# A change to a kernel

A Trainium2 kernel in raw Bass. Each change is traced through the code before it is run; then its result is given, and at the end why.

## The inputs

From the reference program:

~~~python
D_MODEL = 1024
BATCH = 1
SEQ = 256
DEPTH = 2
HEAD_DIM = 64
ROPE_THETA = 10000.0
NORM_EPS = 1e-6
QUERY_BLOCK = 128
A_Q_HEADS = 8
A_KV_HEADS = 2
A_WINDOW = 128
B_HEADS = 8
C_HEADS = 8
C_PATTERNS = ((128, 1), (512, 4), (2048, 16))
D_HEADS = 8
MOBA_BLOCK = 256
MOBA_TOPK = 3
MOBA_Q_CHUNK = 16
PEER_HEADS = 8
PEER_N_KEYS = 128
PEER_N_EXPERTS = PEER_N_KEYS * PEER_N_KEYS
PEER_TOPK = 16
PEER_D_KEY = 256
PEER_TOKEN_CHUNK = 128
N_EVEN = (DEPTH + 1) // 2
N_ODD = DEPTH // 2
AB_IN = (A_Q_HEADS + 2 * A_KV_HEADS + 3 * B_HEADS) * HEAD_DIM
AB_OUT = (A_Q_HEADS + B_HEADS) * HEAD_DIM
CD_IN = 3 * (C_HEADS + D_HEADS) * HEAD_DIM
CD_OUT = (C_HEADS + D_HEADS) * HEAD_DIM
kernel_name = 'hybrid_swa_stick_dilated_moba_peer'
_drawn_inputs = setup_inputs
def setup_inputs(seed: int = 0) -> dict:
    key = jax.random.key(seed)
    ks = jax.random.split(key, 21)
    D = D_MODEL
    def nrm(k, shape, scale):
        return jax.random.normal(k, shape, jnp.float32) * scale
    return {
        'x': nrm(ks[0], (BATCH, SEQ, D), 1.0),
        'c': nrm(ks[1], (BATCH, D), 1.0),
        'ada_w': nrm(ks[2], (DEPTH, D, 6 * D), 0.5 * D ** -0.5),
        'ada_b': nrm(ks[3], (DEPTH, 6 * D), 0.02),
        'norm_mix_g': 1.0 + nrm(ks[4], (DEPTH, D), 0.02),
        'norm_ffn_g': 1.0 + nrm(ks[5], (DEPTH, D), 0.02),
        'w_in_ab': nrm(ks[6], (N_EVEN, D, AB_IN), D ** -0.5),
        'w_out_ab': nrm(ks[7], (N_EVEN, AB_OUT, D), AB_OUT ** -0.5),
        'sinks_a': nrm(ks[8], (N_EVEN, A_Q_HEADS), 1.0),
        'qnorm_a': 1.0 + nrm(ks[9], (N_EVEN, HEAD_DIM), 0.02),
        'knorm_a': 1.0 + nrm(ks[10], (N_EVEN, HEAD_DIM), 0.02),
        'w_in_cd': nrm(ks[11], (N_ODD, D, CD_IN), D ** -0.5),
        'w_out_cd': nrm(ks[12], (N_ODD, CD_OUT, D), CD_OUT ** -0.5),
        'qnorm_c': 1.0 + nrm(ks[13], (N_ODD, HEAD_DIM), 0.02),
        'knorm_c': 1.0 + nrm(ks[14], (N_ODD, HEAD_DIM), 0.02),
        'qnorm_d': 1.0 + nrm(ks[15], (N_ODD, HEAD_DIM), 0.02),
        'knorm_d': 1.0 + nrm(ks[16], (N_ODD, HEAD_DIM), 0.02),
        'peer_wq': nrm(ks[17], (DEPTH, D, PEER_HEADS * PEER_D_KEY), D ** -0.5),
        'peer_subkeys': nrm(ks[18], (DEPTH, 2, PEER_N_KEYS, PEER_D_KEY // 2), (PEER_D_KEY // 2) ** -0.5),
        'peer_u': nrm(ks[19], (DEPTH, PEER_N_EXPERTS, D), D ** -0.5),
        'peer_v': nrm(ks[20], (DEPTH, PEER_N_EXPERTS, D), 1.0),
    }
def setup_inputs(seed=0):
    import zlib
    import numpy as np
    out = dict(_drawn_inputs(seed))
    spreads = {}
    factors = {'norm_mix_g': 2.89,
     'sinks_a': 4.446,
     'qnorm_a': 6.495,
     'knorm_a': 5.92,
     'qnorm_c': 8.0,
     'knorm_c': 8.0,
     'qnorm_d': 8.0,
     'knorm_d': 8.0}
    for name, (base, spread) in spreads.items():
        noise = np.random.default_rng([zlib.crc32(name.encode()), seed]).standard_normal(out[name].shape)
        drawn = base * np.exp(spread * noise) if base else spread * noise
        out[name] = jnp.asarray(drawn.astype(out[name].dtype))
    for name, factor in factors.items():
        out[name] = (out[name] * factor).astype(out[name].dtype)
    return out
~~~

## The kernel

This version passes the check below. Parts that the changes do not touch are left out, as marked.

~~~python
import numpy as np
from contextlib import ExitStack
import concourse.bass as bass
from concourse import mybir
F32 = mybir.dt.float32
F32R = mybir.dt.float32r
U32 = mybir.dt.uint32
ALU = mybir.AluOpType
ACT = mybir.ActivationFunctionType
AX = mybir.AxisListType.X
P = 128
T = 256
TILES = T // P
D = 1024
KC = D // P
HD = 64
NH = 8
LAYERS = 2
EPS = 1e-6
BIG = 1e30
SCALE = HD ** -0.5
TRI = 3 * P
NKEYS = 128
PHEADS = 8
TOPK = 16
NE = NKEYS * NKEYS
ROUTES = PHEADS * TOPK
U_STEP = 8
V_STEP = 4
V_PLAIN = 32
RING = 4
CONST = {}
# ... lines 33 to 38 left out
CONST_N = _at
def constants():
    c = np.zeros((P, CONST_N), np.float32)
    def put(name, a):
        c[:, CONST[name][0]:CONST[name][1]] = a
# ... lines 44 to 67 left out
def spread(a, axis, n):
    a = a.unsqueeze(axis)
    shape = list(a.shape)
    shape[axis] = n
    return a.to_broadcast(shape)
def trunk_kernel(nc, x, c, ada_w, ada_b, norm_mix_g, norm_ffn_g, w_in_ab, w_out_ab, sinks_a, qnorm_a,
# ... lines 74 to 76 left out
    with ctx:
        base = (nc.sbuf_base + 31) // 32 * 32
        KB = 1024
        def at(name, kb, shape, dt=F32):
            return nc.alloc_sbuf_tensor_at(name, [P] + shape, dt, offset=base + int(kb * KB))
        W = at("W", 0, [NKEYS, T])
# ... lines 83 to 86 left out
        qk_T = [at(f"qk_T{n}", 64 + 4 * n, [4, T]) for n in range(4)]
# ... lines 88 to 91 left out
        pT = at("pT", 28, [4, TRI])
        e_abs = at("e_abs", 34, [4, TRI])
        wq = at("wq", 0, [KC, 2048])
        wq_hi = [at(f"wq_hi{n}", 96 + 8 * n, [KC, 2 * P], F32R) for n in range(2)]
        wq_lo = [at(f"wq_lo{n}", 112 + 8 * n, [KC, 2 * P], F32R) for n in range(2)]
        hf = at("hf", 72, [TILES, D])
        qryT = at("qryT", 80, [2 * PHEADS, T])
        xs = at("xs", 128, [TILES, D])
        mod = at("mod", 136, [6, D])
        cst = at("cst", 160, [CONST_N])
        hT = at("hT", 172, [KC, T])
# ... lines 103 to 109 left out
        g_mix = at("g_mix", 188, [D])
        g_ffn = at("g_ffn", 136, [D])
# ... lines 112 to 114 left out
        S = at("S", 112, [TILES * PHEADS, 2, NKEYS])
# ... lines 116 to 129 left out
        yg = at("yg", 180, [TILES, D])
# ... lines 131 to 134 left out
        subk_T = at("subk_T", 202, [2, P])
# ... lines 136 to 138 left out
        stat = at("stat", 207.625, [8])
# ... lines 140 to 149 left out
        ps = ctx.enter_context(nc.psum_tensor("ps", [P, 8, 512], F32))
        x_keep = nc.dram_tensor("x_keep", [TILES, P, D], F32, kind="Internal").ap()
        gate_keep = nc.dram_tensor("gate_keep", [1, D], F32, kind="Internal").ap()
        def sem(name):
            return ctx.enter_context(nc.semaphore(name))
        def k_(name):
            a, b = CONST[name]
            return cst[:, a:b]
        cst_in, x_in, out_sem = sem("tables_in"), sem("x_in"), sem("out_done")
        layer_done = sem("layer_done")
        COUNTS = dict(
# ... lines 161 to 164 left out
            ada_sum=12, mix_T=4, proj=10, qk_turned=4, scores=4, p_turned=4, y=4, w_out_mult=2, subk_turned=1,
            ffn_T=4, qry=8, S_mult=8, u_mult=NKEYS + 4, routes_turned=1, gate_mult=T // 4 + 4,
            v_mult=NKEYS + 4, v_all=1,
            acc_zero=1, ada_1_used=3 * KC + 2, ada_used=12, mix_norm=2, ssq=1, roped=2, masked=4, p_ready=2, softplus=2, log_w=2, max=2, mixed=2, ffn_norm=2,
            x_read=1, ffn_lo=4, wq_lo=6, u_turned=NKEYS + RING, route_step=0, gate_in=1, routed=1, gated=T // 4 + 4,
            hot_dve=T // 4 + 4, cols_dve=T // 16, dve_held=0, zeros=1, v_lo=NKEYS + RING,
            c_exp=1, ada_done=12, mix_rms=1, hT=4, proj_out=10, qk_rms=1, qk_T=4, ln_done=2, pT=4, exp=2, y_out=4,
            subk_T=1, ffn_rms=1, ffn_hi=4, wq_hi=8, qry_out=8, S_out=8, u_gelu=NKEYS // 2 + 4, u_hi=NKEYS, act_held=0,
            hot_act=T // 4 + 4, cols_act=T // 16, gap=T // 16, gate_exp=1, routes_T=1, v_hi=NKEYS,
            acc_1_zero=3, wq_lo_pool=2,
            u_lo=NKEYS + 4, hot_pool=T // 4 + 4, cols_pool=T // 16, pool_held=0)
        SEMS = {n: sem(n) for n in COUNTS}
        def w_in(l, n):
            return (w_in_cd_sb if l else w_in_ab_sb)[n][:, :, :]
        def acc(l, n):
            return acc_1[:, n, :] if l else acc_a[:, n, :] if n < 4 else acc_b[:, n - 4, :]
        def ada_bank(l, n):
            return 4 + n % 4 if l == 0 and n >= 4 else n % 4
        def ada_buf(n):
            buf = [n % 3 if n < 4 else 1 + n % 2 for n in range(12)]
            before = [m for m in range(n) if buf[m] == buf[n]]
            return buf[n], len(before), before[-1] if before else None
        def s(name):
            return SEMS[name]
        def after(name, l, count):
            return SEMS[name], count + COUNTS[name] * l if l else count
        chain = {n: sem(f"{n}_step") for n in ("dve", "act", "pool")}
        steps = {n: 0 for n in chain}
        def link(eng, name, ins):
            steps[name] += 1
            ins.then_inc(chain[name], 1)
            eng.wait_ge(chain[name], steps[name])
# ... lines 197 to 199 left out
        SETS = [[(0, 512), (512, 256), (1792, 512), (768, 512), (1280, 512)],
                [(0, 512), (512, 512), (1536, 512), (2048, 512), (1024, 512), (2560, 512)]]
        TOKEN_SETS = [3, 6]
        GROUPS = [2 * TOKEN_SETS[0] + 4, 2 * TOKEN_SETS[1]]
        NORMS = [[(0, 0, 8, 0), (1, 0, 2, 1)],
                 [(0, 0, 8, 0), (1, 0, 8, 1), (2, 0, 8, 2), (3, 0, 8, 3)]]
        def perm(a):
            return a.rearrange("t (q c j) -> t c q j", q=4, c=KC)
        uv = peer_u.rearrange("l (g i j) (q d) -> l q j i g d", g=4, i=32, q=4)
        vv = peer_v.rearrange("l (i j) d -> l j i d", j=NKEYS)
        QT = [[(qk_T[0], qk_T[1]), (qk_T[2], qk_T[3])]] * 2
        def v_at(l, q, i):
            if l == 0:
                return (1, P + HD * q) if q < 2 else (2, HD * (4 * (q - 2) + i))
            return (4 if q < 2 else 5, HD * (4 * (q % 2) + i))
        def pick(R, half, dst):
            eq = cand[:, :, :]
            R(nc.vector.tensor_tensor(eq, spread(topf[:, 2, :], 2, TOPK), spread(iota[:, 0:TOPK], 1, TOPK),
                                      ALU.is_equal))
            R(nc.vector.tensor_tensor(eq, eq, spread(topf[:, half, :], 1, TOPK), ALU.mult))
            R(nc.vector.tensor_reduce(dst, eq, AX, ALU.add))
# ... lines 221 to 223 left out
            def load_ada(n):
                buf, _, last = ada_buf(n)
                if last is not None:
                    sp.wait_ge(*after("ada_used", 0, last + 1))
                sp.dma_start(ada[buf][:, :, :],
                             ada_w[0].rearrange("(p c) n -> p c n", c=KC)[:, :, 512 * n:512 * n + 512]
                             ).then_inc(s(f"ada_in{buf}"), 16)
# ... lines 231 to 242 left out
                def load_w_in(n, l=l):
                    a, m = SETS[l][n]
                    sp.dma_start(w_in(l, n), w_in_l[l].rearrange("(p c) n -> p c n", c=KC)[:, :, a:a + m]
                                 ).then_inc(s(f"w_in{n}"), 16)
# ... lines 247 to 292 left out
                def load_v(blk, b):
                    sp.wait_ge(*after("v_lo", l, blk + 1))
                    sp.dma_start(ring[b][:, :], vv[l, bass.ds(blk, 1)].rearrange("a i d -> (a i) d")
                                 ).then_inc(s(f"v_in{b}"), 16)
# ... lines 297 to 300 left out
                    def load_bias(third):
                        sp.wait_ge(*after("acc_1_zero", 0, third + 1))
                        sp.dma_start(acc_1[0:1, 4 * third:4 * third + 4, :],
                                     ada_b[1:2, 2048 * third:2048 * third + 2048].rearrange("a (m d) -> a m d", m=4)
                                     ).then_inc(s(f"ada_1_b{third}"), 16)
# ... lines 306 to 329 left out
        def _(pe):
            mm, tr = nc.tensor.matmul, nc.tensor.transpose
            pe.wait_ge(cst_in, 32)
            for l in range(LAYERS):
                pe.wait_ge(*after("cst_in", l, 16))
                def ada_sums(n0, n1):
                    for n in range(n0, n1):
                        if l == 0:
                            pe.wait_ge(*after("ada_used", 0, n + 1))
                        if n >= 4:
                            pe.wait_ge(*after("ada_done", l, n - 3))
                        mm(ps[:, ada_bank(l, n), :], k_("neg_ones"), acc(l, n), start=True, stop=True
                           ).then_inc(s("ada_sum"), 1)
# ... lines 343 to 382 left out
                def q_of(q, i):
                    e = 64 * (i % 2)
                    return (QT[l][q // 2][0][e:e + 64, 2 * (q % 2) + i // 2, :],
                            QT[l][q // 2][1][e:e + 64, 2 * (q % 2) + i // 2 if (l, q // 2) != (0, 0) else q % 2, :])
                def scores(q):
                    if q:
                        pe.wait_ge(*after("masked", l, q))
                    for i in range(4):
                        qq, kk = q_of(q, i)
                        if l == 0 and q >= 2:
                            mm(ps[:, i, 0:T], kk[:, 0:P], qq, start=True, stop=True)
                            last = mm(ps[:, i, T:TRI], kk[:, P:T], qq[:, P:T], start=True, stop=True)
                        else:
                            mm(ps[:, i, 0:P], qq[:, 0:P], kk[:, 0:P], start=True, stop=True)
                            last = mm(ps[:, i, P:TRI], qq[:, P:T], kk, start=True, stop=True)
                    last.then_inc(s("scores"), 1)
                def turn_p(q):
                    buf = sc[q % 2]
                    if q:
                        pe.wait_ge(*after("y_out", l, q))
                    if l == 0 and q >= 2:
                        pe.wait_ge(*after("softplus", l, q - 1))
# ... lines 405 to 416 left out
                def times_v(q):
                    pe.wait_ge(*after("pT", l, q + 1))
                    for i in range(4):
                        e = 64 * (i % 2)
                        buf, col = v_at(l, q, i)
                        v = tok[buf]
                        mm(ps[e:e + 64, 4 + i // 2, 0:T], v[:, 0, col:col + HD], pT[:, i, 0:T], start=True, stop=False)
                        last = mm(ps[e:e + 64, 4 + i // 2, P:T], v[:, 1, col:col + HD], pT[:, i, T:TRI],
                                  start=False, stop=True)
                    last.then_inc(s("y"), 1)
                pe.wait_ge(*after("qk_T", l, 2 * len(NORMS[l])))
                scores(0)
                scores(1)
                for q in range(4):
                    turn_p(q)
                    if q < 2:
                        scores(q + 2)
                    times_v(q)
                pe.wait_ge(*after("y_out", l, 4))
                if l == 0:
                    ada_sums(4, 6)
                pe.wait_ge(*after("w_out", l, 16))
                for t in range(TILES):
                    for half in range(2):
                        for k in range(KC):
                            last = mm(ps[:, 2 * t + half, :], yT[:, k, P * t:P * t + P],
                                      w_out[:, k, 512 * half:512 * half + 512], start=k == 0, stop=k == KC - 1)
                    last.then_inc(s("w_out_mult"), 1)
                if l == 0:
                    ada_sums(6, 12)
                pe.wait_ge(*after("ada_done", l, 12))
                pe.wait_ge(*after("subk", l, 16))
                for a in range(2):
                    last = tr(ps[:, 4, P * a:P * a + P], subk[:, a, :], ident[:, :])
                last.then_inc(s("subk_turned"), 1)
                for t in range(TILES):
                    pe.wait_ge(*after("ffn_norm", l, t + 1))
                    for half in range(2):
                        if t:
# ... lines 456 to 460 left out
                for g in range(PHEADS):
                    if g >= 4:
                        pe.wait_ge(*after("qry_out", l, g - 3))
                    pe.wait_ge(*after("wq_hi", l, g + 1))
                    pe.wait_ge(*(after("wq_lo_pool", l, g + 1) if g < 2 else after("wq_lo", l, g - 1)))
                    for j in range(2):
# ... lines 467 to 472 left out
                    last.then_inc(s("qry"), 1)
                pe.wait_ge(*after("qry_out", l, PHEADS))
                pe.wait_ge(*after("subk_T", l, 1))
                for n in range(8):
                    t, g = n // 4, n % 4
                    if n >= 4:
                        pe.wait_ge(*after("S_out", l, n - 3))
                    for j in range(4):
                        last = mm(ps[:, 4 + n % 4, P * j:P * j + P], qryT[:, 4 * g + j, P * t:P * t + P],
# ... lines 482 to 519 left out
                with pe.Fori(0, NKEYS // V_STEP) as it:
                    for b in range(V_STEP):
                        pe.wait_ge(*after("v_hi", l, it * V_STEP + (b + 1)))
                        pe.wait_ge(*after("v_lo", l, it * V_STEP + (b + 1 + RING)))
                        for w, v in ((w_hi[b], hi[b]), (w_lo[b], hi[b]), (w_hi[b], lo[b % 2])):
                            for g in range(4):
# ... lines 526 to 533 left out
        def _(dve):
            V = nc.vector
            L = lambda ins: link(dve, "dve", ins)
            for l in range(LAYERS):
                if l:
                    dve.wait_ge(layer_done, l)
                def ada_products(n0, n1):
                    for n in range(n0, n1):
                        buf, use, _ = ada_buf(n)
                        dve.wait_ge(*after(f"ada_in{buf}", 0, 16 * (use + 1)))
                        for k in range(KC):
                            ins = V.scalar_tensor_tensor(acc(0, n), ada[buf][:, k, :], silu[:, k:k + 1], acc(0, n),
                                                         ALU.mult, ALU.add)
                            if k < KC - 1:
                                L(ins)
                        ins.then_inc(s("ada_used"), 1)
                if l == 0:
                    V.memset(acc_a[:, :, :], 0.0)
                    V.memset(acc_b[:, :, :], 0.0).then_inc(s("acc_zero"), 1)
                    dve.wait_ge(*after("c_exp", 0, 1))
                    L(V.tensor_scalar(cond[:, 2, :], cond[:, 1, :], 1.0, None, ALU.add))
                    L(V.reciprocal(cond[:, 3, :], cond[:, 2, :]))
                    L(V.tensor_tensor(silu[:, :], cond[:, 3, :], cond[:, 0, :], ALU.mult))
                    dve.wait_ge(*after("ada_b", 0, 32))
                    ada_products(0, 4)
                    dve.wait_ge(cst_in, 32)
                    dve.wait_ge(x_in, 16)
                dve.wait_ge(*after("ada_done", l, 4))
                def norm(gain, gain_in, scale, shift, mid, add, done, rms):
                    dve.wait_ge(*after(gain_in, l, 16))
                    L(V.scalar_tensor_tensor(gain[:, :], mod[:, scale, :], 1.0, gain[:, :], ALU.add, ALU.mult))
                    dve.wait_ge(*after(rms, l, 1))
                    L(V.reciprocal(stat[:, 4:6], stat[:, 2:4]))
                    for t in range(TILES):
                        L(V.scalar_tensor_tensor(mid[:, t, :], xs[:, t, :], stat[:, 4 + t:5 + t], gain[:, :],
                                                 ALU.mult, ALU.mult))
                        add(t, mod[:, shift, :]).then_inc(done, 1)
                def add_mix(t, shift):
                    return V.tensor_tensor(h[:, t, :], h[:, t, :], shift, ALU.add)
                def add_ffn(t, shift):
                    return V.tensor_tensor(hf[:, t, :].rearrange("p (c q j) -> p q c j", c=KC, q=4),
                                           yg[:, t, :].rearrange("p (q c j) -> p q c j", c=KC, q=4),
                                           shift.rearrange("p (q c j) -> p q c j", c=KC, q=4), ALU.add)
                norm(g_mix, "g_mix", 1, 0, h, add_mix, s("mix_norm"), "mix_rms")
                if l == 0:
                    ada_products(4, 6)
                else:
                    dve.wait_ge(*after("ada_sum", l, 12))
                dve.wait_ge(*after("proj", l, 4))
                dve.wait_ge(*after("gains", l, 16 * (3 if l == 0 else 4)))
# ... lines 584 to 594 left out
                for pair in range(len(NORMS[l]) // 2):
                    norms = [(n, *NORMS[l][n]) for n in (2 * pair, 2 * pair + 1)]
                    for n, b, c0, heads, _ in norms:
                        dve.wait_ge(*after("proj_out", l, 2 * n + 2))
                        xv = tok[b][:, :, c0:c0 + heads * HD]
                        sq = turned[0][:, :, 0:heads * HD]
# ... lines 601 to 606 left out
                    if l == 0:
                        ada_products(6, 7)
                    dve.wait_ge(*after("qk_rms", l, pair + 1))
                    c1 = 32 * pair + (20 if l == 0 else 32)
                    L(V.reciprocal(ssq[:, 1, 32 * pair:c1], ssq[:, 1, 32 * pair:c1]))
# ... lines 612 to 634 left out
                def mask_scores(q):
                    buf, top = sc[q % 2], smax[q % 2]
                    dve.wait_ge(*after("scores", l, q + 1))
                    if q >= 2:
                        dve.wait_ge(*after("p_turned", l, q - 1))
                    if l == 0 and q >= 2:
                        dve.wait_ge(*after("ln_done", l, q - 1))
                        V.scalar_tensor_tensor(buf[:, :, :], ps[:, 0:4, 0:TRI], 0.0, e_abs[:, :, :],
                                               ALU.max, ALU.add).then_inc(s("masked"), 1)
                        dve.wait_ge(*after("masked", l, q + 1))
                        V.tensor_tensor(buf[:, :, :], buf[:, :, :], spread(k_("past"), 1, 4),
                                        ALU.mult).then_inc(s("softplus"), 1)
                        return
                    mask = k_("mask_a" if l == 0 else "mask_c" if q < 2 else "mask_d")
                    V.tensor_tensor(buf[:, :, :], ps[:, 0:4, 0:TRI], spread(mask, 1, 4),
                                    ALU.add).then_inc(s("masked"), 1)
                    dve.wait_ge(*after("masked", l, q + 1))
                    V.tensor_reduce(top[:, 0, :, 0], buf[:, :, 0:P], AX, ALU.max)
                    L(V.tensor_reduce(top[:, 0, :, 1], buf[:, :, P:TRI], AX, ALU.max))
                    if l == 0:
                        sk = spread(sink[:, 4 * q:4 * q + 4], 2, 2)
                        L(V.tensor_scalar(top[:, 2, :, :], sk, 1 / SCALE, None, ALU.mult))
                        L(V.tensor_tensor(top[:, 0, :, :], top[:, 0, :, :], top[:, 2, :, :], ALU.max))
                        L(V.tensor_scalar(top[:, 0, :, :], top[:, 0, :, :], -SCALE, None, ALU.mult))
                        V.tensor_tensor(top[:, 2, :, :], top[:, 0, :, :], sk, ALU.add).then_inc(s("max"), 1)
                    else:
                        V.tensor_scalar(top[:, 0, :, :], top[:, 0, :, :], -SCALE, None,
                                        ALU.mult).then_inc(s("max"), 1)
                def weigh(q):
                    buf, top = sc[q % 2], smax[q % 2]
                    if l == 0 and q >= 2:
                        dve.wait_ge(*after("p_turned", l, q + 1))
                        dve.wait_ge(*after("y", l, q))
                        V.tensor_tensor(pT[:, :, :], ps[:, 4:8, 0:TRI], spread(k_("not_past"), 1, 4),
                                        ALU.add).then_inc(s("log_w"), 1)
                        return
                    dve.wait_ge(*after("exp", l, q + 1))
                    if l == 0:
                        L(V.tensor_tensor(top[:, 1, :, :], top[:, 1, :, :], top[:, 2, :, :], ALU.add))
                    L(V.reciprocal(top[:, 1, :, :], top[:, 1, :, :]))
                    V.tensor_tensor(buf[:, :, 0:P], buf[:, :, 0:P], spread(top[:, 1, :, 0], 2, P), ALU.mult)
                    V.tensor_tensor(buf[:, :, P:TRI], buf[:, :, P:TRI], spread(top[:, 1, :, 1], 2, 2 * P),
                                    ALU.mult).then_inc(s("p_ready"), 1)
                mask_scores(0)
                for q in range(4):
                    if q < 3:
                        mask_scores(q + 1)
                    weigh(q)
                    if l == 0 and q < 2:
                        ada_products(10 + q, 11 + q)
                dve.wait_ge(*after("ada_done", l, 6))
                for t in range(TILES):
                    dve.wait_ge(*after("w_out_mult", l, t + 1))
                    y = ps[:, 2 * t:2 * t + 2, :]
                    L(V.tensor_tensor(yg[:, t, :], y.rearrange("p a n -> p (a n)"), mod[:, 2, :], ALU.mult))
                    V.tensor_tensor(xs[:, t, :], xs[:, t, :], yg[:, t, :], ALU.add).then_inc(s("mixed"), 1)
                dve.wait_ge(*after("ada_done", l, 12))
                norm(g_ffn, "g_ffn", 4, 3, yg, add_ffn, s("ffn_norm"), "ffn_rms")
                V.tensor_copy(stat[:, 0:1], stat[:, 0:1]).then_inc(s("x_read"), 1)
                for t in range(TILES):
                    for half_ in range(2):
                        dve.wait_ge(*after("ffn_hi", l, 2 * t + half_ + 1))
                        V.tensor_tensor(hT_lo[:, 4 * half_:4 * half_ + 4, P * t:P * t + P],
                                        ps[:, 6 + half_, :].rearrange("p (c t) -> p c t", c=4),
                                        hT_hi[:, 4 * half_:4 * half_ + 4, P * t:P * t + P],
                                        ALU.subtract).then_inc(s("ffn_lo"), 1)
                for g in range(2, PHEADS):
                    dve.wait_ge(*after("wq_hi", l, g + 1))
                    dve.wait_ge(*after("qry", l, g - 1))
                    V.tensor_tensor(wq_lo[g % 2][:, :, :], wq[:, :, 2 * P * g:2 * P * g + 2 * P],
                                    wq_hi[g % 2][:, :, :], ALU.subtract).then_inc(s("wq_lo"), 1)
                dve.wait_ge(*after("S_out", l, 8))
                dve.wait_ge(*after("x_kept", l, 32))
                dve.sem_inc(s("u_turned"), RING)
                with dve.Fori(0, NKEYS // U_STEP) as it:
                    def turn(b):
                        dve.wait_ge(*after(f"u_in{b % RING}", l, it * (U_STEP // RING * 64) + 64 * (b // RING + 1)))
                        dve.wait_ge(*after("u_lo", l, it * U_STEP + (b + 1)))
                        V.transpose(uT[b % 4][:, :], ring[b % RING][:, :]).then_inc(s("u_turned"), 1)
                    rs = s("route_step")
                    n_ = [0]
                    def R(ins):
                        n_[0] += 1
                        ins.then_inc(rs, 1)
                        dve.wait_ge(rs, n_[0])
                    def top16(src, spare, vals, idx):
                        R(V.max(vals[:, 0:8], src))
                        V.max_index(idx[:, 0:8], vals[:, 0:8], src)
                        R(V.match_replace(spare, vals[:, 0:8], src, -3e38))
                        R(V.max(vals[:, 8:16], spare))
                        R(V.max_index(idx[:, 8:16], vals[:, 8:16], spare))
# ... lines 726 to 766 left out
                    def rows(b):
                        dve.wait_ge(*after("gate_mult", l, it * 4 + (b + 1)))
                        if b % 2 == 0:
                            c = cols["dve"][:, :, 4 * b:4 * b + 1]
                            V.tensor_scalar(one_2[:, b, 0, :], iota[:, :], c[:, 0, :], c[:, 1, :],
                                            ALU.is_equal, ALU.mult)
                        V.tensor_tensor(one_1[:, b, :, :], spread(iota[:, :], 1, 4),
                                        spread(routes_T[:, 0, bass.ds(it * 16 + 4 * b, 4)], 2, NKEYS),
                                        ALU.is_equal).then_inc(s("hot_dve"), 1)
                    def times(b):
                        dve.wait_ge(*after("gate_mult", l, it * 4 + (b + 5)))
                        w = W[:, :, bass.ds(it * 16 + 4 * b, 4)].rearrange("p j t -> p t j")
                        V.tensor_tensor(w, w, ps[:, b, :].rearrange("p (t j) -> p t j", t=4),
                                        ALU.mult).then_inc(s("gated"), 1)
# ... lines 781 to 791 left out
                def split_v(blk, b):
                    dve.wait_ge(*after("v_hi", l, blk + 1))
                    V.tensor_tensor(w_lo[b][:, :], W[:, bass.ds(blk, 1), :].rearrange("p a t -> p (a t)"),
                                    w_hi[b][:, :], ALU.subtract)
                    dve.wait_ge(*after("v_mult", l, blk + 3))
                    V.tensor_tensor(lo[b % 2][:, :], ring[b][:, :], hi[b][:, :],
                                    ALU.subtract).then_inc(s("v_lo"), 1)
# ... lines 799 to 801 left out
                if l == 0:
                    dve.sem_inc(s("ada_1_used"), 2)
                    for third in range(3):
                        dve.wait_ge(*after(f"ada_1_b{third}", 0, 16))
                        a1 = acc_1[:, 4 * third:4 * third + 4, :].rearrange("p m n -> p (m n)")
                        with dve.Fori(0, KC // 2) as it:
                            for b in range(2 * V_STEP):
                                split_v(it * 2 * V_STEP + (V_PLAIN + 2 * V_STEP * (KC // 2) * third + b), b % V_STEP)
                                if b % V_STEP == 1:
# ... lines 811 to 813 left out
                                    V.scalar_tensor_tensor(a1, ada_1[r][:, :], silu[:, bass.ds(it * 2 + r, 1)], a1,
                                                           ALU.mult, ALU.add).then_inc(s("ada_1_used"), 1)
                dve.wait_ge(*after("v_all", l, 1))
                dve.wait_ge(*after("x_back", l, 32))
                for t in range(TILES):
                    L(V.tensor_tensor(yg[:, t, :], ps[:, 4 + 2 * t:6 + 2 * t, :].rearrange("p a n -> p (a n)"),
                                      gate_b[:, :], ALU.mult))
                    L(V.tensor_tensor(xs[:, t, :], x_back[:, t, :], yg[:, t, :], ALU.add))
                V.tensor_copy(stat[:, 0:1], xs[:, 0, 0:1]).then_inc(layer_done, 1)
        @block.scalar
        def _(act):
            A = nc.scalar.activation
            L = lambda ins: link(act, "act", ins)
            for l in range(LAYERS):
                if l == 0:
                    act.wait_ge(*after("c_in", 0, 16))
                    A(cond[:, 1, :], cond[:, 0, :], ACT.Exp, scale=-1.0).then_inc(s("c_exp"), 1)
                def ada_out(n0, n1):
                    for n in range(n0, n1):
                        act.wait_ge(*after("ada_sum", l, n + 1))
                        A(mod[:, n // 2, 512 * (n % 2):512 * (n % 2) + 512], ps[:, ada_bank(l, n), :], ACT.Copy,
                          scale=-1.0).then_inc(s("ada_done"), 1)
                def rms(dst, done):
                    for t in range(TILES):
                        L(A(dst[:, t, :], xs[:, t, :], ACT.Square, accum_out=stat[:, t:t + 1]))
                    L(A(stat[:, 2:4], stat[:, 0:2], ACT.Copy, scale=1.0 / D, bias=EPS))
                    A(stat[:, 2:4], stat[:, 2:4], ACT.Sqrt).then_inc(done, 1)
                ada_out(0, 4)
                if l == 0:
                    act.wait_ge(x_in, 16)
                else:
                    act.wait_ge(layer_done, l)
                rms(h, s("mix_rms"))
                if l:
                    ada_out(4, 12)
                for n in range(4):
                    act.wait_ge(*after("mix_T", l, n + 1))
                    t, half = n // 2, n % 2
                    A(hT[:, 4 * half:4 * half + 4, P * t:P * t + P], ps[:, 4 + n, :].rearrange("p (c t) -> p c t", c=4),
                      ACT.Copy).then_inc(s("hT"), 1)
                g = 0
                for n, (a, m) in enumerate(SETS[l]):
                    for t in range(2):
                        act.wait_ge(*after("proj", l, g + 1))
                        if n < TOKEN_SETS[l]:
                            A(tok[n][:, t, 0:m], ps[:, g % 8, 0:m], ACT.Copy).then_inc(s("proj_out"), 1)
                        else:
                            A(qk_T[n - 1][:, 2 * t:2 * t + 2, :], ps[:, g % 8, :].rearrange("p (a t) -> p a t", a=2),
                              ACT.Copy, scale=SCALE if n == 3 else 1.0).then_inc(s("proj_out"), 1)
                        g += 1
                        if g in (6, 10) and g // 4 <= len(NORMS[l]) // 2:
# ... lines 865 to 867 left out
                            L(A(ssq[:, 1, c0:c1], ssq[:, 0, c0:c1], ACT.Copy, scale=1.0 / HD, bias=EPS))
                            A(ssq[:, 1, c0:c1], ssq[:, 1, c0:c1], ACT.Sqrt).then_inc(s("qk_rms"), 1)
                for n, (_, _, heads, _) in enumerate(NORMS[l]):
                    for t in range(TILES):
                        act.wait_ge(*after("qk_turned", l, 2 * n + t + 1))
                        w = heads * HD // P if heads == 8 else 2
                        A(qk_T[n][:, 0:w, P * t:P * t + P],
                          ps[:, (2 * n + t) % 4, 0:P * w].rearrange("p (a t) -> p a t", a=w),
                          ACT.Copy).then_inc(s("qk_T"), 1)
                def exps(q):
                    buf, top = sc[q % 2], smax[q % 2]
                    if l == 0 and q >= 2:
# ... lines 880 to 883 left out
                        L(A(e_abs[:, :, :], e_abs[:, :, :], ACT.Exp, scale=-1.0))
                        A(e_abs[:, :, :], e_abs[:, :, :], ACT.Ln, bias=1.0).then_inc(s("ln_done"), 1)
                        return
                    act.wait_ge(*after("max", l, q + 1))
                    if l == 0:
                        A(top[:, 2, :, :], top[:, 2, :, :], ACT.Exp)
                    for i in range(4):
                        A(buf[:, i, 0:P], buf[:, i, 0:P], ACT.Exp, bias=top[:, 0, i, 0:1], scale=SCALE,
                          accum_out=top[:, 1, i, 0:1])
                        last = A(buf[:, i, P:TRI], buf[:, i, P:TRI], ACT.Exp, bias=top[:, 0, i, 1:2], scale=SCALE,
                                 accum_out=top[:, 1, i, 1:2])
                    last.then_inc(s("exp"), 1)
                exps(0)
                for q in range(4):
                    if q < 3:
                        exps(q + 1)
                    if l == 0 and q >= 2:
                        act.wait_ge(*after("log_w", l, q - 1))
                        A(pT[:, :, :], pT[:, :, :], ACT.Exp).then_inc(s("pT"), 1)
                    else:
                        act.wait_ge(*after("p_turned", l, q + 1))
                        A(pT[:, :, :], ps[:, 4:8, 0:TRI], ACT.Copy).then_inc(s("pT"), 1)
                    act.wait_ge(*after("y", l, q + 1))
                    A(yT[:, 2 * q:2 * q + 2, :], ps[:, 4:6, 0:T], ACT.Copy).then_inc(s("y_out"), 1)
                if l == 0:
                    ada_out(4, 12)
                act.wait_ge(*after("subk_turned", l, 1))
                A(subk_T[:, :, :], ps[:, 4, 0:2 * P].rearrange("p (a n) -> p a n", a=2), ACT.Copy
                  ).then_inc(s("subk_T"), 1)
                def wq_part(g):
                    A(wq_hi[g % 2][:, :, :], wq[:, :, 2 * P * g:2 * P * g + 2 * P], ACT.Copy).then_inc(s("wq_hi"), 1)
                act.wait_ge(*after("w_out_mult", l, TILES))
                act.wait_ge(*after("wq", l, 64))
                wq_part(0)
                wq_part(1)
                act.wait_ge(*after("mixed", l, TILES))
                rms(hf, s("ffn_rms"))
                for n in range(4):
                    act.wait_ge(*after("ffn_T", l, n + 1))
                    t, half = n // 2, n % 2
                    src = ps[:, 6 + half, :].rearrange("p (c t) -> p c t", c=4)
                    A(hT_hi[:, 4 * half:4 * half + 4, P * t:P * t + P], src, ACT.Copy).then_inc(s("ffn_hi"), 1)
                for g in range(PHEADS):
                    act.wait_ge(*after("qry", l, g + 1))
                    if g < PHEADS - 2:
                        wq_part(g + 2)
                    A(qryT[:, 2 * g:2 * g + 2, :], ps[:, g % 4, :].rearrange("p (a t) -> p a t", a=2),
                      ACT.Copy).then_inc(s("qry_out"), 1)
                for n in range(8):
                    act.wait_ge(*after("S_mult", l, n + 1))
                    A(S[:, 2 * n:2 * n + 2, :, :], ps[:, 4 + n % 4, :].rearrange("p (a h n) -> p a h n", a=2, h=2),
                      ACT.Copy).then_inc(s("S_out"), 1)
                act.wait_ge(*after("x_kept", l, 32))
                act.sem_inc(s("u_gelu"), 4)
                def u_hi(it, b):
                    act.wait_ge(*after("u_turned", l, it * U_STEP + (b + 1 + RING)))
                    act.wait_ge(*after("u_mult", l, it * U_STEP + (b + 1)))
                    A(hi[b % 4][:, :].rearrange("p (c g i) -> p c g i", c=KC, g=4),
                      uT[b % 4][:, :].rearrange("p (g c i) -> p c g i", g=4, c=KC), ACT.Copy
                      ).then_inc(s("u_hi"), 1)
                def gelu(it, pair):
                    act.wait_ge(*after("u_mult", l, it * U_STEP + (2 * pair + 6)))
                    act.sem_inc(s("act_held"), 1)
                    A(W[:, bass.ds(it * U_STEP + 2 * pair, 2), :],
                      ps[:, pair, :].rearrange("p (a t) -> p a t", a=2), ACT.Gelu).then_inc(s("u_gelu"), 1)
                def turn(it, last):
                    for b in range(3, U_STEP + 3):
                        if b < U_STEP or not last:
                            u_hi(it, b)
                        if b % 2:
                            gelu(it, b // 2 - 1)
# ... lines 955 to 961 left out
                act.wait_ge(*after("routes_turned", l, 1))
                A(routes_T[:, :, :], ps[:, 4:7, 0:T], ACT.Copy).then_inc(s("routes_T"), 1)
                act.wait_ge(*after("routes_T", l, 1))
                act.sem_inc(s("hot_act"), 4)
                with act.Fori(0, T // 16) as it:
                    act.wait_ge(*after("hot_act", l, it * 4 + 4))
                    act.sem_inc(s("act_held"), 1)
# ... lines 969 to 978 left out
                        act.sem_inc(s("act_held"), 1)
                        if b == 0:
                            act.wait_ge(*after("gap", l, it + 1))
                            act.sem_inc(s("act_held"), 1)
# ... lines 983 to 991 left out
                        act.sem_inc(s("act_held"), 1)
# ... lines 993 to 1037 left out
_INS = ['x', 'c', 'ada_w', 'ada_b', 'norm_mix_g', 'norm_ffn_g', 'w_in_ab', 'w_out_ab', 'sinks_a', 'qnorm_a',
        'knorm_a', 'w_in_cd', 'w_out_cd', 'qnorm_c', 'knorm_c', 'qnorm_d', 'knorm_d', 'peer_wq',
        'peer_subkeys', 'peer_u', 'peer_v']
def kernel(**inputs):
# ... lines 1042 to 1045 left out
    for name in _INS:
        a = np.ascontiguousarray(inputs[name])
        arrays[f"in_{name}"] = a
        args.append(nc.dram_tensor(f"in_{name}", a.shape, mybir.dt.from_np(a.dtype), kind="ExternalInput").ap())
    arrays["const"] = constants()
    args.append(nc.dram_tensor("const", (P, CONST_N), F32, kind="ExternalInput").ap())
    args.append(nc.dram_tensor("out", (1, T, D), F32, kind="ExternalOutput").ap())
# ... lines 1053 to 1056 left out
~~~

## The check

Each version is built for the chip and then run in the instruction-level simulator with its race detector on. The run must end, and the outputs must be finite and agree with the reference within bounds. A version can fail by a data race, a semaphore race, a deadlock, NaN or inf, wrong values, a read of memory that it has not written, or a refusal by the build. The simulator fills memory that was never written with NaN and refuses most reads of bytes that still belong to an earlier tile.

## Change 1, to the kernel above

~~~diff
--- before.py
+++ after.py
@@ -168,8 +168,8 @@
             acc_zero=1, ada_1_used=3 * KC + 2, ada_used=12, mix_norm=2, ssq=1, roped=2, masked=4, p_ready=2, softplus=2, log_w=2, max=2, mixed=2, ffn_norm=2,
             x_read=1, ffn_lo=4, wq_lo=6, u_turned=NKEYS + RING, route_step=0, gate_in=1, routed=1, gated=T // 4 + 4,
             hot_dve=T // 4 + 4, cols_dve=T // 16, dve_held=0, zeros=1, v_lo=NKEYS + RING,
-            c_exp=1, ada_done=12, mix_rms=1, hT=4, proj_out=10, qk_rms=1, qk_T=4, ln_done=2, pT=4, exp=2, y_out=4,
-            subk_T=1, ffn_rms=1, ffn_hi=4, wq_hi=8, qry_out=8, S_out=8, u_gelu=NKEYS // 2 + 4, u_hi=NKEYS, act_held=0,
+            c_exp=1, ada_done=12, mix_rms=2, hT=4, proj_out=10, qk_rms=1, qk_T=4, ln_done=2, pT=4, exp=2, y_out=4,
+            subk_T=1, ffn_rms=2, ffn_hi=4, wq_hi=8, qry_out=8, S_out=8, u_gelu=NKEYS // 2 + 4, u_hi=NKEYS, act_held=0,
             hot_act=T // 4 + 4, cols_act=T // 16, gap=T // 16, gate_exp=1, routes_T=1, v_hi=NKEYS,
             acc_1_zero=3, wq_lo_pool=2,
             u_lo=NKEYS + 4, hot_pool=T // 4 + 4, cols_pool=T // 16, pool_held=0)
@@ -434,7 +434,7 @@
                     times_v(q)
                 pe.wait_ge(*after("y_out", l, 4))
                 if l == 0:
-                    ada_sums(4, 6)
+                    ada_sums(4, 12)
                 pe.wait_ge(*after("w_out", l, 16))
                 for t in range(TILES):
                     for half in range(2):
@@ -442,8 +442,6 @@
                             last = mm(ps[:, 2 * t + half, :], yT[:, k, P * t:P * t + P],
                                       w_out[:, k, 512 * half:512 * half + 512], start=k == 0, stop=k == KC - 1)
                     last.then_inc(s("w_out_mult"), 1)
-                if l == 0:
-                    ada_sums(6, 12)
                 pe.wait_ge(*after("ada_done", l, 12))
                 pe.wait_ge(*after("subk", l, 16))
                 for a in range(2):
@@ -559,22 +557,24 @@
                     dve.wait_ge(cst_in, 32)
                     dve.wait_ge(x_in, 16)
                 dve.wait_ge(*after("ada_done", l, 4))
-                def norm(gain, gain_in, scale, shift, mid, add, done, rms):
+                def gain_of(gain, gain_in, scale):
                     dve.wait_ge(*after(gain_in, l, 16))
                     L(V.scalar_tensor_tensor(gain[:, :], mod[:, scale, :], 1.0, gain[:, :], ALU.add, ALU.mult))
-                    dve.wait_ge(*after(rms, l, 1))
-                    L(V.reciprocal(stat[:, 4:6], stat[:, 2:4]))
-                    for t in range(TILES):
-                        L(V.scalar_tensor_tensor(mid[:, t, :], xs[:, t, :], stat[:, 4 + t:5 + t], gain[:, :],
-                                                 ALU.mult, ALU.mult))
-                        add(t, mod[:, shift, :]).then_inc(done, 1)
+                def norm(t, gain, shift, mid, add, done, rms):
+                    dve.wait_ge(*after(rms, l, t + 1))
+                    L(V.reciprocal(stat[:, 4 + t:5 + t], stat[:, 2 + t:3 + t]))
+                    L(V.scalar_tensor_tensor(mid[:, t, :], xs[:, t, :], stat[:, 4 + t:5 + t], gain[:, :],
+                                             ALU.mult, ALU.mult))
+                    add(t, mod[:, shift, :]).then_inc(done, 1)
                 def add_mix(t, shift):
                     return V.tensor_tensor(h[:, t, :], h[:, t, :], shift, ALU.add)
                 def add_ffn(t, shift):
                     return V.tensor_tensor(hf[:, t, :].rearrange("p (c q j) -> p q c j", c=KC, q=4),
                                            yg[:, t, :].rearrange("p (q c j) -> p q c j", c=KC, q=4),
                                            shift.rearrange("p (q c j) -> p q c j", c=KC, q=4), ALU.add)
-                norm(g_mix, "g_mix", 1, 0, h, add_mix, s("mix_norm"), "mix_rms")
+                gain_of(g_mix, "g_mix", 1)
+                for t in range(TILES):
+                    norm(t, g_mix, 0, h, add_mix, s("mix_norm"), "mix_rms")
                 if l == 0:
                     ada_products(4, 6)
                 else:
@@ -676,20 +676,23 @@
                     V.tensor_tensor(buf[:, :, P:TRI], buf[:, :, P:TRI], spread(top[:, 1, :, 1], 2, 2 * P),
                                     ALU.mult).then_inc(s("p_ready"), 1)
                 mask_scores(0)
-                for q in range(4):
-                    if q < 3:
-                        mask_scores(q + 1)
+                mask_scores(1)
+                weigh(0)
+                weigh(1)
+                if l == 0:
+                    ada_products(10, 12)
+                for q in (2, 3):
+                    mask_scores(q)
                     weigh(q)
-                    if l == 0 and q < 2:
-                        ada_products(10 + q, 11 + q)
-                dve.wait_ge(*after("ada_done", l, 6))
+                dve.wait_ge(*after("ada_done", l, 12))
+                gain_of(g_ffn, "g_ffn", 4)
                 for t in range(TILES):
                     dve.wait_ge(*after("w_out_mult", l, t + 1))
                     y = ps[:, 2 * t:2 * t + 2, :]
                     L(V.tensor_tensor(yg[:, t, :], y.rearrange("p a n -> p (a n)"), mod[:, 2, :], ALU.mult))
-                    V.tensor_tensor(xs[:, t, :], xs[:, t, :], yg[:, t, :], ALU.add).then_inc(s("mixed"), 1)
-                dve.wait_ge(*after("ada_done", l, 12))
-                norm(g_ffn, "g_ffn", 4, 3, yg, add_ffn, s("ffn_norm"), "ffn_rms")
+                    L(V.tensor_tensor(xs[:, t, :], xs[:, t, :], yg[:, t, :], ALU.add))
+                    V.tensor_copy(stat[:, 5:6], stat[:, 5:6]).then_inc(s("mixed"), 1)
+                    norm(t, g_ffn, 3, yg, add_ffn, s("ffn_norm"), "ffn_rms")
                 V.tensor_copy(stat[:, 0:1], stat[:, 0:1]).then_inc(s("x_read"), 1)
                 for t in range(TILES):
                     for half_ in range(2):
@@ -698,6 +701,7 @@
                                         ps[:, 6 + half_, :].rearrange("p (c t) -> p c t", c=4),
                                         hT_hi[:, 4 * half_:4 * half_ + 4, P * t:P * t + P],
                                         ALU.subtract).then_inc(s("ffn_lo"), 1)
+                dve.sem_inc(s("u_turned"), RING)
                 for g in range(2, PHEADS):
                     dve.wait_ge(*after("wq_hi", l, g + 1))
                     dve.wait_ge(*after("qry", l, g - 1))
@@ -705,7 +709,6 @@
                                     wq_hi[g % 2][:, :, :], ALU.subtract).then_inc(s("wq_lo"), 1)
                 dve.wait_ge(*after("S_out", l, 8))
                 dve.wait_ge(*after("x_kept", l, 32))
-                dve.sem_inc(s("u_turned"), RING)
                 with dve.Fori(0, NKEYS // U_STEP) as it:
                     def turn(b):
                         dve.wait_ge(*after(f"u_in{b % RING}", l, it * (U_STEP // RING * 64) + 64 * (b // RING + 1)))
@@ -833,17 +836,17 @@
                         act.wait_ge(*after("ada_sum", l, n + 1))
                         A(mod[:, n // 2, 512 * (n % 2):512 * (n % 2) + 512], ps[:, ada_bank(l, n), :], ACT.Copy,
                           scale=-1.0).then_inc(s("ada_done"), 1)
-                def rms(dst, done):
-                    for t in range(TILES):
-                        L(A(dst[:, t, :], xs[:, t, :], ACT.Square, accum_out=stat[:, t:t + 1]))
-                    L(A(stat[:, 2:4], stat[:, 0:2], ACT.Copy, scale=1.0 / D, bias=EPS))
-                    A(stat[:, 2:4], stat[:, 2:4], ACT.Sqrt).then_inc(done, 1)
+                def rms(t, dst, done):
+                    L(A(dst[:, t, :], xs[:, t, :], ACT.Square, accum_out=stat[:, t:t + 1]))
+                    L(A(stat[:, 2 + t:3 + t], stat[:, t:t + 1], ACT.Copy, scale=1.0 / D, bias=EPS))
+                    A(stat[:, 2 + t:3 + t], stat[:, 2 + t:3 + t], ACT.Sqrt).then_inc(done, 1)
                 ada_out(0, 4)
                 if l == 0:
                     act.wait_ge(x_in, 16)
                 else:
                     act.wait_ge(layer_done, l)
-                rms(h, s("mix_rms"))
+                for t in range(TILES):
+                    rms(t, h, s("mix_rms"))
                 if l:
                     ada_out(4, 12)
                 for n in range(4):
@@ -907,22 +910,24 @@
                     A(yT[:, 2 * q:2 * q + 2, :], ps[:, 4:6, 0:T], ACT.Copy).then_inc(s("y_out"), 1)
                 if l == 0:
                     ada_out(4, 12)
-                act.wait_ge(*after("subk_turned", l, 1))
-                A(subk_T[:, :, :], ps[:, 4, 0:2 * P].rearrange("p (a n) -> p a n", a=2), ACT.Copy
-                  ).then_inc(s("subk_T"), 1)
                 def wq_part(g):
                     A(wq_hi[g % 2][:, :, :], wq[:, :, 2 * P * g:2 * P * g + 2 * P], ACT.Copy).then_inc(s("wq_hi"), 1)
+                act.wait_ge(*after("mixed", l, 1))
+                rms(0, hf, s("ffn_rms"))
                 act.wait_ge(*after("w_out_mult", l, TILES))
                 act.wait_ge(*after("wq", l, 64))
                 wq_part(0)
-                wq_part(1)
                 act.wait_ge(*after("mixed", l, TILES))
-                rms(hf, s("ffn_rms"))
+                rms(1, hf, s("ffn_rms"))
                 for n in range(4):
                     act.wait_ge(*after("ffn_T", l, n + 1))
                     t, half = n // 2, n % 2
                     src = ps[:, 6 + half, :].rearrange("p (c t) -> p c t", c=4)
                     A(hT_hi[:, 4 * half:4 * half + 4, P * t:P * t + P], src, ACT.Copy).then_inc(s("ffn_hi"), 1)
+                wq_part(1)
+                act.wait_ge(*after("subk_turned", l, 1))
+                A(subk_T[:, :, :], ps[:, 4, 0:2 * P].rearrange("p (a n) -> p a n", a=2), ACT.Copy
+                  ).then_inc(s("subk_T"), 1)
                 for g in range(PHEADS):
                     act.wait_ge(*after("qry", l, g + 1))
                     if g < PHEADS - 2:
~~~

### Trace

1. Hunks in order.
- Counts: `mix_rms` and `ffn_rms` go from 1 to 2.
- PE: `ada_sums(4, 12)` runs whole before the w_out product (banks 4-7 against 0-3).
- DVE: `norm` is split into `gain_of` and a per-tile `norm` (`stat` columns 4 and 5, `h`, `yg`, `hf`).
- DVE attention: the order is now mask 0, mask 1, weigh 0, weigh 1, ada 10-11, mask 2, weigh 2, mask 3, weigh 3.
- DVE mix: `gain_of(g_ffn)` moves ahead of the residual; `mixed` moves to a copy of `stat[:, 5:6]`; ffn norm is interleaved per tile.
- DVE: `sem_inc(u_turned, RING)` moves ahead of the wq_lo loop.
- ACT: `rms` goes per tile; `rms(0, hf)` precedes the full w_out wait; `wq_part(1)` and the `subk_T` copy move after the ffn copies.

2. Counts. `rms` increments once per tile, so each layer gives 2. `after("ffn_rms", l, t + 1)` asks 1, 2 in layer 0 and 3, 4 in layer 1. ACT is the only printed incrementer, and its `link` waits serialise the two tiles. The counts agree.

3. Could `ada_sums(4, 12)` stall ahead of w_out? It needs `ada_used` 12. DVE issues products 10 and 11 before mask 2, and PE reaches this line only after `y_out` 4, so they do not depend on it. n=4 waits `ada_done` 1; n=8 (bank 4 again) waits `ada_done` 5; n=11 waits 8. ACT runs `ada_out(4, 12)` straight after its fourth `y_out`, without w_out in between. Sums 4-7 go out, then each of 8-11 follows one copy. No cycle.

4. Banks there: 4+n%4 is 4..7, last read by the yT copy before `y_out` 4 and by the log-weight read, which precedes `pT`. W_out writes 0-3, and `subk_turned` writes bank 4 after `ada_done` 12. Disjoint or waited.

5. Attention order, layer 0. weigh(1) needs `exp` 2; ACT's exps(1) needs `max` 2, from mask 1. PE: turn 0, scores 2 (`masked` 2), times_v 0, turn 1, scores 3 (`masked` 3). Mask 2 needs `scores` 3, `p_turned` 1 and `ln_done` 1. ACT reaches exps(2) after `y_out` 1, which PE gives before scores 3. So scores 3 waits on mask 2, and mask 2 waits on nothing behind scores 3. Part of exps is left out; its printed `ln_done` follows `e_abs` only.

6. weigh(2) now precedes mask 3. It needs `p_turned` 3 and `y` 2. Turn 2 needs `y_out` 2 and `softplus` 1, the latter from mask 2. Its `log_w` 1 frees ACT's pT, times_v 2 and `y_out` 3. Mask 3 needs `scores` 4, `p_turned` 2 and `ln_done` 2, the last from exps(3) ahead of ACT's `log_w` wait. Turn 3 then gets `softplus` 2. No loop closes.

7. Layer 1: mask 2 needs `scores` 3 and `p_turned` 1, giving `masked` 3 and `max` 3. weigh(2) needs `exp` 3, which ACT does in trip q=1 before its `p_turned` 2 wait. Mask 3 needs `scores` 4, issued after `masked` 3. ACT trip q=2 waits `max` 4 from mask 3, which needs only `p_turned` 2. It runs. `sc[0]` and `smax[0]` are reused at mask 2 after weigh(0) and `p_turned` 1, so the reuse is ordered too.

8. Mix norm per tile: ACT writes `h[:, 1]`, `stat` 1 and 3 while DVE works on `h[:, 0]`, `stat` 2 and 4, after `mix_rms` 1. Columns and rows are disjoint; every dependent DVE read follows an `L` wait.

9. Is `stat[:, 5:6]` written before the copy? The mix norm for t=1 wrote column 5 in the same layer. The xs add is linked first, so `mixed` follows a completed add. The t=0 copy is ordered before the t=1 copy through `mixed` 1, ACT, `ffn_rms` 1; the t=1 copy precedes the column-5 reciprocal through `mixed` 2 and `ffn_rms` 2.

10. Cycle over `mixed`? ACT waits `mixed` 1, runs rms(0), then waits `w_out_mult` 2 and `wq`. DVE norm(0) gets `ffn_rms` 1, then adds tile 1 and gives `mixed` 2; only then does norm(1) need `ffn_rms` 2. Even a `wq` load gated on `mixed` 2 would be served. PE gives `w_out_mult` 2 without DVE.

11. `gain_of(g_ffn)` now precedes `mixed`. `g_ffn` at 136 is mod[0], used last by the mix add; later `ada_out` writes begin at mod[2], so no overwrite follows. The load's own wait is left out: a queue order with it behind a `mixed` wait would hang, but no printed line shows that.

12. rms(0) and norm(0) write `hf[:, 0]`, 72 to 76 KiB, while PE may still multiply tile 1 of w_out. `qk_T[2]` at 72 was read by scores, finished before `y_out` 4. The offsets of `yT` and `w_out` are left out. The wait on `w_out_mult` 2 stays before `wq_part(0)`, which writes at 96. A collision at 72 cannot be shown from the printed code.

13. `wq_part(1)` later: qry g=1 waits `wq_hi` 2, and g=0 needs only `wq_hi` 1 and `wq_lo_pool` 1. ACT reaches part 1 after four `ffn_T`, none of which needs it. The `subk_T` copy later: bank 4 stays untouched, since ffn uses 6-7 and qry 0-3, and S starts after `subk_T` 1. qry 0-3 need no `subk_T`.

14. Early `u_turned`: it can release ring loads before `S_out` 8, and it comes ahead of DVE's own wait on `x_kept`. A sequencer increment does not mean earlier engine work has finished, as the Trainium skill's PSUM page warns for a trailing nop. Yet DVE has passed `ffn_hi` 4, which follows both ffn norms and the PE transposes, so the ffn norms' reads of `mod`, `g_ffn` and xs are done. What can remain in flight on DVE is the last two `hT_lo` subtracts, which a live ring cannot overlap because `hT_lo` serves later. A full W spans 0 to 128 KiB, so the ring should lie above it, away from wq, wq_hi and S. Whether it touches xs or the saved gate before `x_kept`, or `subk`, depends on left-out offsets and loader waits.

15. `u_turned` counting: RING from the early increment, then 128 from transposes later in DVE program order; ACT waits from 1+RING upward. Total 132 per layer holds, and no two increments compete.

16. Forecast: no printed line gives a certain fault. The riskiest new accesses are the ring fill released by the early `u_turned` and the `hf` write under tile 1 of w_out. The first is held by `ffn_hi` 4 for everything the ffn norms read; the second has its printed old tenant, `qk_T`, closed by `y_out` 4. A data race through hidden overlays is the main remaining risk, a hang over the `g_ffn` load the lesser. A pass is likelier.

Verdict before the run: it passes the check (chance of passing: 70 in 100).

### Result

The version passed the check.

## Why change 1 passed

A near version read memory that it had not written, or went out of bounds:

~~~text
RuntimeError: Attempt to read data for sbuf tensor stat_148 (id: 105) accessed memory that's uninitialized
~~~

From that version to this one:

~~~diff
--- before.py
+++ after.py
@@ -692,5 +692,5 @@
                     L(V.tensor_tensor(yg[:, t, :], y.rearrange("p a n -> p (a n)"), mod[:, 2, :], ALU.mult))
                     L(V.tensor_tensor(xs[:, t, :], xs[:, t, :], yg[:, t, :], ALU.add))
-                    V.tensor_copy(stat[:, 6:7], stat[:, 6:7]).then_inc(s("mixed"), 1)
+                    V.tensor_copy(stat[:, 5:6], stat[:, 5:6]).then_inc(s("mixed"), 1)
                     norm(t, g_ffn, 3, yg, add_ffn, s("ffn_norm"), "ffn_rms")
                 V.tensor_copy(stat[:, 0:1], stat[:, 0:1]).then_inc(s("x_read"), 1)
~~~

The easiest place to break was the carrier of `mixed`. `V.tensor_copy(stat[:, 5:6], stat[:, 5:6]).then_inc(s("mixed"), 1)` reads `stat`, at t = 0 before the feed-forward norm of either tile has run. `stat` is `[8]` wide. The new `norm` writes `stat[:, 4 + t:5 + t]`, and in layer 0 the mix norm has already run for t = 0 and t = 1, so columns 4 and 5 hold values. The mix norm's `L` links put the write of column 5 before this copy.

The near version copied `stat[:, 6:7]` at the same place. The run stopped on `sbuf tensor stat_148` with memory "that's uninitialized". No other printed line writes column 6, and this line alone differs between the two versions, so the refused read is this copy, first made for t = 0 in layer 0. The rule, that bytes must be written before they are read, comes from the check and the message.

The result added for `xs` is safe as well: its add goes through `L`, so DVE waits for it before the copy that raises `mixed`, and ACT's `rms(t, hf, ...)` reads `xs` after that. The DVE order mask 2, weigh 2, mask 3, weigh 3 has no cycle, because neither `log_w` 1 in layer 0 nor `exp` 3 in layer 1 needs anything from mask 3.

On a chip. No chip run of this version is shown, and a pass in the simulator leaves that open.

The trace in hindsight. The forecast was right. Step 9 decided it: it asked who wrote column 5 and named the mix norm for t = 1, the point on which the near version failed.

Step 5 is false in "`y_out` 1, which PE gives before scores 3": ACT increments `y_out`; PE gives `y` 1, and its `turn_p(1)` waits for `y_out` 1 before `scores(3)`. The conclusion of no cycle still stands.

Steps 11, 12 and 14 rested on left-out lines: the `g_ffn` load's wait, the offsets of `yT` and `w_out`, and the ring's offsets and loader waits. The run settles those doubts for this check: no hang, and no race reported on `hf` or on the ring released by the early `u_turned`.

To carry over. When a dummy copy is added only to carry a semaphore increment, check that the exact column it reads was written earlier in the first layer.
